# A change to a kernel

A Trainium2 kernel in raw Bass. Each change is traced through the code before it is run; then its result is given, and at the end why.

## The inputs

From the reference program:

~~~python
D_MODEL = 1024
BATCH = 1
SEQ = 256
DEPTH = 2
N_MIXERS = 2
PLE_DIM = 256
FFN_HIDDEN = ((8 * D_MODEL // 3 + 255) // 256) * 256
DA_HEADS = 8
DA_HEAD_DIM = D_MODEL // (2 * DA_HEADS)
Q_BLOCK = 128
NA_HEADS = 16
NA_HEAD_DIM = D_MODEL // NA_HEADS
GRID_W = 64
NA_KR = 8
NA_KC = 16
NORM_EPS = 1e-6
SUBLN_EPS = 1e-5
DEPTH_2 = 1
N_META = 16
D_MIX = D_MODEL
HEAD_DIM = 64
D_ATTN = D_MIX // 2
N_ATTN_HEADS = D_ATTN // HEAD_DIM
D_CONV = D_MIX - D_ATTN
N_CONV_GROUPS = D_CONV // HEAD_DIM
CONV_WIDTH = 3
D_FF = 4 * D_MODEL
EPS = 1e-5
NEG_INF = -1e30
D_IN_PROJ = 3 * D_ATTN + N_ATTN_HEADS + 3 * D_CONV
_drawn_inputs = setup_inputs
def setup_inputs(seed=0):
    out = dict(first_inputs(seed))
    for name, value in second_inputs(seed + 1).items():
        if name != "x":
            out[name + "_2"] = value
    return out
def setup_inputs(seed=0):
    import zlib
    import numpy as np
    out = dict(_drawn_inputs(seed))
    spreads = {}
    factors = {'norm_ple': 4.416,
     'da_lambda_k1': 8.0,
     'da_lambda_q2': 8.0,
     'out_norm_g_2': 3.834,
     'norm_mlp_g_2': 3.586,
     'final_norm_g_2': 2.697}
    for name, (base, spread) in spreads.items():
        noise = np.random.default_rng([zlib.crc32(name.encode()), seed]).standard_normal(out[name].shape)
        drawn = base * np.exp(spread * noise) if base else spread * noise
        out[name] = __import__('jax').numpy.asarray(drawn.astype(out[name].dtype))
    for name, factor in factors.items():
        out[name] = (out[name] * factor).astype(out[name].dtype)
    return out
~~~

## The kernel

This version passes the check below. Parts that the changes do not touch are left out, as marked.

~~~python
import math
from contextlib import ExitStack
import concourse.bass as bass
from concourse import mybir
ALU = mybir.AluOpType
ACT = mybir.ActivationFunctionType
F32 = mybir.dt.float32
F32R = mybir.dt.float32r
I32 = mybir.dt.int32
AX_X = mybir.AxisListType.X
P = 128
D = 1024
S = 256
TB = S // P
# ... lines 15 to 20 stand in the diff
LAYERS = 2
FFN = 2816
# ... lines 23 to 27 left out
MASKED = -1e30
GRID = 64
# ... lines 30 to 35 stand in the diff
        self.place = {k: n + 1 for n, k in enumerate(keys)}
        assert len(self.place) == len(keys)
    def nth(self, *key):
        return self.place[key]
def two_blocks_kernel(nc, t, out):
    ctx = ExitStack()
    with ctx:
        def sb(name, shape, dt=F32):
            return ctx.enter_context(nc.sbuf_tensor(name, shape, dt))
# ... lines 45 to 47 left out
        def add_cols(w, n0, halves=(0, 1)):
            wv = w.rearrange("(k p) n -> p k n", p=P)
            for kh in halves:
                units.append([(0, 512, wv[:, 4 * kh:4 * kh + 4, n0:n0 + 512])])
# ... lines 52 to 58 left out
        first = {}
        ffn_shape = {}
        for l in range(LAYERS):
            wqkv = t["da_w_qkv"][0] if l == 0 else t["na_w_qkv"][0]
            wo = t["da_w_o"][0] if l == 0 else t["na_w_o"][0]
# ... lines 64 to 71 left out
            n_it = FFN // 256
# ... lines 73 to 87 left out
        for part in "qkvbcu":
            first["in", part] = len(units)
# ... lines 90 to 103 stand in the diff
                add_rows(t["w_ff2_2"][0], 4 * (j - 1) + 2)
        NU = len(units)
        raw = sb("raw", [P, RAW, UNIT])
        wh = sb("wh", [P, RING, UNIT], F32R)
# ... lines 108 to 115 stand in the diff
        k_reg = kb_reg[:, 0:2176]
        b_reg = kb_reg[:, 2176:2176 + 16 * NEAR]
        v_reg = sb("v_reg", [P, 2048])
        ah = sb("ah", [P, 1024], F32R)
        al = sb("al", [P, 1024], F32R)
        p_in = sb("p_in", [P, 512])
        prob = sb("prob", [P, 3, 512])
        pt = sb("pt", [P, 2, 512])
        ident = sb("ident", [P, P])
# ... lines 125 to 131 left out
        r_sq = sb("r_sq", [P, 6, 2])
# ... lines 133 to 145 left out
        bank = [ctx.enter_context(nc.psum_tensor(f"bank{i}", [P, 512], F32)) for i in range(8)]
        q_t = q_reg[:, :].rearrange("p (g s) -> p g s", g=8)
        k_t = k_reg[:, 0:2048].rearrange("p (g s) -> p g s", g=8)
        pp = k_reg[:, 0:2048].rearrange("p (b n) -> p b n", b=TB)
# ... lines 150 to 152 left out
        e_s = q_reg[:, 0:1024].rearrange("p (b n) -> p b n", b=TB)
        a_s = v_reg[:, 0:1024].rearrange("p (b n) -> p b n", b=TB)
# ... lines 155 to 186 left out
        wf_h = ah[:, :].rearrange("p (k m) -> p k m", k=KD)
        wf_l = al[:, :].rearrange("p (k m) -> p k m", k=KD)
# ... lines 189 to 195 stand in the diff
        TURNS = []
# ... lines 197 to 203 stand in the diff
        for n in NORMS:
            if n == "fin1":
# ... lines 206 to 213 stand in the diff
        ATT = [(l, i) for l in range(3) for i in range(16)]
        ITS = [(l, j, b) for l in range(3) for j in range(ffn_shape[l][0]) for b in range(2)]
# ... lines 216 to 218 left out
        s_used = sem("unit_used")
        sumsq = Order(sem("sumsq"), SQ)
        normed = Order(sem("normed"), NRM)
        rooted = Order(sem("rooted"), [(n,) for n in LATER if n != "mix1"])
        turned = Order(sem("turned"), TURNS)
        turned_hi = Order(sem("turned_hi"), TURNS)
        turned_lo = Order(sem("turned_lo"), TURNS)
# ... lines 226 to 228 left out
        diag_ready = Order(sem("diag_ready"), [("mix1",), ("mix2",)])
        r_spread = Order(sem("r_spread"), [("mix1",), ("mix2",)])
        r_ready = Order(sem("r_ready"), [("mix1",), ("mix2",)])
# ... lines 232 to 243 left out
        heads = Order(sem("heads"), [(0, c, b) for c in range(2) for b in range(2)] + [(2, 1), (2, 0)])
        emb_turned = Order(sem("emb_turned"), [(l,) for l in range(2)])
        emb_hi = Order(sem("emb_hi"), [(l,) for l in range(2)])
        emb_lo = Order(sem("emb_lo"), [(l,) for l in range(2)])
        pp_done = Order(sem("pp_done"), [(l,) for l in range(2)])
# ... lines 249 to 262 stand in the diff
        act_a = Order(sem("act_a"), ITS)
        a_turned = Order(sem("a_turned"), ITS)
        a_hi = Order(sem("a_hi"), ITS)
        a_lo = Order(sem("a_lo"), ITS)
# ... lines 267 to 301 left out
        def used(eng, u):
            eng.wait_ge(s_used, u + 1)
        def wait(eng, order, *key):
            eng.wait_ge(order.sem, order.nth(*key))
        def turn_bank(name, b, c):
            if (name, c) == ("att2", 1):
                return bank[2 + b]
# ... lines 309 to 314 stand in the diff
        @block.sync
        def _(sp):
            for b in range(TB):
                sp.dma_start(h[:, b, :], t["x"][0].rearrange("(b p) n -> p b n", p=P)[:, b, :]).then_inc(s_x[b], 16)
            for i in range(NU):
                if i >= RAW:
                    sp.wait_ge(s_lo, i - RAW + 1)
                dst = raw[:, i % RAW, :]
                dst = dst.rearrange("p (k n) -> p k n", n=1024 if units[i][0][1] == 1024 else 512)
                for c0, c1, src in units[i]:
                    sp.dma_start(dst[:, :, c0:c1], src).then_inc(s_raw[i % RAW], 16)
            for b in range(TB):
                wait(sp, normed, "fin2", b, 1)
# ... lines 328 to 335 left out
        def _(pool):
# ... lines 337 to 428 left out
        def _(act):
# ... lines 430 to 443 left out
            def square(name, b, c, junk, src=h):
                i = 4 * NORMS.index(name) + 2 * b + c
                nc.scalar.activation(junk, src[:, b, 512 * c:512 * c + 512], ACT.Square, scale=D ** -0.5,
                                     accum_out=stat[:, i:i + 1]).then_inc(sumsq.sem, 1)
            def squares_and_turns(stage, name, c):
                for b in range(TB):
                    i = 2 * c + b
                    wait(act, added, stage, c, b)
                    square(name, b, c, prob[:, i, :] if i < 3 else pt[:, 0, :])
                    turn_hi(name, b, c)
            def turn_hi(name, b, c):
                wait(act, turned, name, b, c)
                nc.scalar.activation(xh[:, 4 * c:4 * c + 4, tok(b)],
                                     turn_bank(name, b, c)[:, :].rearrange("p (k s) -> p k s", k=4),
                                     ACT.Copy).then_inc(turned_hi.sem, 1)
# ... lines 459 to 463 left out
            act.dma_start(meta_gain, t["norm_mix_g_2"][0].partition_broadcast(META)).then_inc(s_meta, 16)
# ... lines 465 to 473 left out
            act.wait_ge(s_meta, 32)
            nc.scalar.activation(meta_n, meta_s, ACT.Square, scale=D ** -0.5,
# ... lines 476 to 482 stand in the diff
            def attention_step(l, s):
                if s < 16:
# ... lines 485 to 513 left out
                if l == 0 and 0 <= e < 16 and e % 4 == 3:
                    g = e // 4
                    wait(act, valued, 0, e)
                    nc.scalar.activation(hn[:, :, 256 * g:256 * g + 256],
                                         bank[7][:, :].rearrange("p (b n) -> p b n", b=TB), ACT.Copy).then_inc(o_out0.sem, 1)
# ... lines 519 to 523 left out
                    for b in range(TB):
                        for m in range(2):
                            at, col = P * (2 * b + m), 4 * b + 2 * (g % 2) + m
# ... lines 527 to 529 left out
            def spread_root(name, src):
                wait(act, r_spread, name)
                nc.scalar.activation(r_cols[:, META:T], src[:, 0:S], ACT.Copy).then_inc(r_ready.sem, 1)
            def feed_forward(l):
                n_it, kt, dn = ffn_shape[l]
                name = f"ffn{l}"
# ... lines 536 to 543 stand in the diff
                            wait(act, rooted, name)
                        if b == 0:
                            wait(act, up_done, l, j)
# ... lines 547 to 556 stand in the diff
                        wait(act, a_turned, l, j, b)
                        nc.scalar.activation(ah[:, 0:256 * kt].rearrange("p (k s) -> p k s", s=S)[:, :, b * P:(b + 1) * P],
                                             bank[6 + b][:, 0:kt * P].rearrange("p (k s) -> p k s", s=P),
                                             ACT.Copy).then_inc(a_hi.sem, 1)
                split_to(first["down", l, n_it - 1] + dn + 3)
            for l in range(LAYERS):
# ... lines 563 to 583 left out
                nc.scalar.activation(ah[:, 512:1024], bank[6][:, :], ACT.Copy).then_inc(emb_hi.sem, 1)
# ... lines 585 to 603 left out
                def pp_out(b):
                    if b == 0:
                        if l == 0:
                            act.wait_ge(s_near, 16)
                        wait(act, pp_done, l)
# ... lines 609 to 619 stand in the diff
                for n in range(2):
# ... lines 621 to 624 left out
                    for b in range(TB):
                        if n == 0:
                            wait(act, rooted, name)
                        if b == 0:
                            wait(act, summed, f"gt{l}", n)
                        else:
                            used(act, u + 1)
# ... lines 632 to 638 stand in the diff
                        at = 512 * (2 * n + b)
                        square("mix1" if l == 0 else "fin1", b, n, q_reg[:, at:at + 512])
                    if l == 1:
                        for b in range(TB):
                            wait(act, normed, "fin1", b, n)
                            at = 2 * T + 512 * (2 * n + b)
# ... lines 645 to 652 left out
            nc.scalar.activation(f_e, f_e, ACT.Exp, scale=-1.0).then_inc(s_fe, 1)
# ... lines 654 to 691 left out
            for c in range(2):
                for b in range(TB):
                    wait(act, added, "dn2", c, b)
                    square("fin2", b, c, hn[:, b, 512 * c:512 * c + 512])
        @block.tensor
        def _(pe):
            def unit(u):
                pe.wait_ge(s_lo, u + 1)
                return wh[:, u % RING, :], wl[:, u % RING, :]
            def three(dst, lhs, rhs, start, stop):
                (lh, ll), (rh, rl) = lhs, rhs
                nc.tensor.matmul(dst, lh, rh, start=start, stop=False, skip_group_check=True)
                nc.tensor.matmul(dst, lh, rl, start=False, stop=False, skip_group_check=True)
                return nc.tensor.matmul(dst, ll, rh, start=False, stop=stop, skip_group_check=True)
            def x_of(k, cols):
                return xh[:, k, cols], xl[:, k, cols]
# ... lines 708 to 724 stand in the diff
                        need(name, b, kh)
# ... lines 726 to 737 stand in the diff
                for m in range(4):
                    cleared = shared and m % 2 == 1
                    for k in range(4):
                        ins = three(dst(m), (w_hi[:, k, m * P:(m + 1) * P], w_lo[:, k, m * P:(m + 1) * P]),
                                    x_of(4 * kh + k, cols), kh == 0 and k == 0 and not cleared,
# ... lines 743 to 750 stand in the diff
            def spread_root(name, dst):
                wait(pe, diag_ready, name)
                pe.wait_ge(s_ident, 3)
                nc.tensor.matmul(dst[:, 0:S], ones[:, :], diag, start=True, stop=True).then_inc(r_spread.sem, 1)
            def pair(first_bank):
                return lambda m: bank[first_bank + m // 2][:, 256 * (m % 2):256 * (m % 2) + 256]
            def attention_step(l, s):
                if s < 16:
# ... lines 759 to 769 left out
                    else:
# ... lines 771 to 774 left out
                        dst = bank[4 + s % 2]
                        nc.tensor.matmul(dst[:, 0:n], minus[:, g, :], f_c[:, 0:n], start=True, stop=False).then_inc(s_pe, 1)
# ... lines 777 to 802 left out
                if 0 <= i < 16:
# ... lines 804 to 809 left out
                    if l == 0:
                        dst = bank[7][:, 256 * b + P * (g % 2):256 * b + P * (g % 2) + P]
# ... lines 812 to 814 left out
                    elif l == 1:
                        for m in range(2):
                            hd = 2 * g + m
                            dst = bank[7][:, 256 * b + 64 * (hd % 4):256 * b + 64 * (hd % 4) + 64]
# ... lines 819 to 822 left out
                    else:
                        dst = bank[7][:, 256 * b + 64 * (g % 4):256 * b + 64 * (g % 4) + 64]
# ... lines 825 to 827 left out
                        ins = nc.tensor.matmul(dst, pt[0:META, b, 256:384], v_meta[:, 64 * g:64 * g + 64],
                                               start=False, stop=True)
                    ins.then_inc(valued.sem, 1)
# ... lines 831 to 873 stand in the diff
                    ins = nc.tensor.transpose(bank[6][:, META * k:META * k + META], meta_n[:, k * P:(k + 1) * P],
                                              ident[0:META, 0:META])
                ins.then_inc(turned.sem, 1)
            pe.wait_ge(s_ident, 1)
            for l in range(LAYERS):
# ... lines 879 to 885 stand in the diff
                        if i >= 2:
                            wait(pe, (q_ready, k_ready, v_ready)[(i - 2) % 3], l, (i - 2) // 3)
# ... lines 888 to 896 stand in the diff
                        if l == 0 and i == 0:
# ... lines 898 to 914 left out
                def wo_units(kh):
                    for n in range(2):
                        yield from tokens_unit(first["wo", l] + 2 * kh + n, kh, (bank[n], bank[2 + n]), f"att{l}", 0, 1,
                                               signal=summed.sem)
                def head_turns(c):
                    for b in range(TB):
                        if l == 0:
                            wait(pe, heads, 0, c, b)
# ... lines 923 to 934 left out
                run(tokens_unit(first["wo", l] + 2, 1, (bank[0], bank[2]), f"att{l}", 0, 1, signal=summed.sem))
                last = tokens_unit(first["wo", l] + 3, 1, (bank[1], bank[3]), f"att{l}", 0, 1, signal=summed.sem)
# ... lines 937 to 941 left out
                w_hi, w_lo = (w.rearrange("p (k n) -> p k n", k=2) for w in unit(first["pp", l]))
# ... lines 943 to 969 stand in the diff
                if kh == 0:
                    spread_root("mix2", bank[2])
            pe.wait_ge(s_wf, 2)
            for k in range(KD):
                ins = three(bank[3][:, 0:T], (wf_h[:, k, :], wf_l[:, k, :]), x_of(k, every), k == 0, k == KD - 1)
            ins.then_inc(s_fdone, 1)
# ... lines 976 to 982 stand in the diff
                for i, part in enumerate("bcu"):
# ... lines 984 to 999 left out
            for s in range(SLOTS - 2, 19):
                attention_step(2, s)
                if s == 14:
                    pe.wait_ge(s_y, 1)
                    for b in range(TB):
                        for m in range(4):
                            ins = nc.tensor.transpose(bank[b][:, m * P:(m + 1) * P], y_s[:, m, b * P:(b + 1) * P],
                                                      ident[:, :])
                    ins.then_inc(s_yturned, 1)
                if s == 17:
# ... lines 1010 to 1023 stand in the diff
            own = [0]
# ... lines 1025 to 1029 left out
            def split_to(n):
                while split[0] < min(n, NU):
                    i = split[0]
                    dve.wait_ge(s_hi, i + 1)
                    nc.vector.tensor_tensor(wl[:, i % RING, :], raw[:, i % RAW, :],
                                            wh[:, i % RING, :].bitcast(F32), ALU.subtract).then_inc(s_lo, 1)
# ... lines 1036 to 1048 left out
            def gain_there(i):
                if i == 0:
                    dve.wait_ge(s_gain_first, 16)
                else:
# ... lines 1053 to 1059 stand in the diff
                r_ = rstd[:, 2 * i:2 * i + 2]
                inv_root(r_, root_x[:, :])
                return r_
            def first_root(b, eps):
                wait(dve, sumsq, "mix0", b, 1)
# ... lines 1065 to 1068 left out
            def norm(name, b, r_):
# ... lines 1070 to 1072 left out
                for c in range(2):
                    cols = slice(512 * c, 512 * c + 512)
                    nc.vector.scalar_tensor_tensor(out=hn[:, b, cols], in0=h[:, b, cols],
                                                   scalar=r_, in1=gains[:, i % 2, cols], op0=ALU.mult,
# ... lines 1077 to 1083 stand in the diff
                                        ALU.mult).then_inc(normed.sem, 1)
            def late_roots(name, eps, factor):
                i = LATER.index(name)
# ... lines 1087 to 1094 left out
            def turn_lo(name, b, c):
                wait(dve, turned_hi, name, b, c)
                dst = (slice(None), slice(4 * c, 4 * c + 4), tok(b))
                nc.vector.tensor_tensor(xl[dst], turn_bank(name, b, c)[:, :].rearrange("p (k s) -> p k s", k=4),
                                        xh[dst].bitcast(F32), ALU.subtract).then_inc(turned_lo.sem, 1)
            def turns_lo(name, c):
# ... lines 1101 to 1107 stand in the diff
                                                bank[2 * b + n][:, :], ALU.add).then_inc(added.sem, 1)
# ... lines 1109 to 1116 stand in the diff
                        wait(dve, summed, stage, n)
                    else:
                        used(dve, units_of[n])
                return done
# ... lines 1121 to 1169 left out
            def head_norms(c):
                if c == 0:
                    dve.wait_ge(s_small, 16 * 7)
                for b in range(TB):
                    for m in range(4):
                        dst = hn[:, b, 512 * c + P * m:512 * c + P * (m + 1)]
                        at = 8 * c + 4 * b + m
                        ins = nc.vector.scalar_tensor_tensor(out=dst, in0=dst, scalar=hst[:, at:at + 1],
                                                             in1=sub_gain[:, :], op0=ALU.mult, op1=ALU.mult)
                    ins.then_inc(heads.sem, 1)
# ... lines 1180 to 1187 left out
            def second_head_norms(c, gain):
                for b in range(TB):
                    half = hn[:, b, 512 * c:512 * c + 512]
                    dst = half.rearrange("p (h d) -> p h d", h=8)
# ... lines 1192 to 1196 left out
                ins.then_inc(heads.sem, 1)
            def feed_forward(l):
                n_it, kt, dn = ffn_shape[l]
                name = f"ffn{l}"
                i_ = LATER.index(name)
# ... lines 1202 to 1223 stand in the diff
                        wait(dve, a_hi, l, j, b)
                        v = (slice(None), slice(None), slice(b * P, (b + 1) * P))
                        nc.vector.tensor_tensor(al[:, 0:256 * kt].rearrange("p (k s) -> p k s", s=S)[v],
                                                bank[6 + b][:, 0:kt * P].rearrange("p (k s) -> p k s", s=P),
                                                ah[:, 0:256 * kt].bitcast(F32).rearrange("p (k s) -> p k s", s=S)[v],
                                                ALU.subtract).then_inc(a_lo.sem, 1)
                u = first["down", l, n_it - 1] + dn
                split_to(u + 3)
                def done(n, b):
                    if (n, b) == (1, 1):
                        used(dve, u - 1)
                    else:
                        wait(dve, summed, f"dn{l}", n, b)
# ... lines 1237 to 1244 left out
            wait(dve, sumsq, "meta", 0, 0)
            dve.wait_ge(s_meta, 32)
            link(nc.vector.tensor_scalar(stat[0:META, 40:41], stat[0:META, 40:41], EPS_2, None, ALU.add))
            inv_root(rstd[0:META, 20:21], stat[0:META, 40:41])
            nc.vector.scalar_tensor_tensor(out=meta_n, in0=meta_s, scalar=rstd[0:META, 20:21], in1=meta_gain,
# ... lines 1250 to 1257 stand in the diff
                                                     scale=1.0, scalar=0.0, op0=ALU.mult, op1=ALU.add,
                                                     accum_out=lam[:, m:m + 1])
# ... lines 1260 to 1270 left out
            nc.vector.tensor_scalar(lam[:, 0:1], lam[:, 2:3], lam[:, 3:4], LAM_INIT, ALU.subtract, ALU.add).then_inc(s_lamr, 1)
# ... lines 1272 to 1441 left out
            for s in range(SLOTS - 2, 19):
# ... lines 1443 to 1469 left out
                if s == 17:
                    turns_lo("att2", 1)
            second_head_stats(0, head_s)
# ... lines 1473 to 1479 stand in the diff
                norm("fin2", b, r_[:, b:b + 1])
LAM_INIT = 0.8 - 0.6 * math.exp(-0.3 * 0)
LATER = ["ffn0", "ple0", "mix1", "ffn1", "ple1", "ffn2"]
# ... lines 1483 to 1497 left out
~~~

## The check

Each version is built for the chip and then run in the instruction-level simulator with its race detector on. The run must end, and the outputs must be finite and agree with the reference within bounds. A version can fail by a data race, a semaphore race, a deadlock, NaN or inf, wrong values, a read of memory that it has not written, or a refusal by the build. The simulator fills memory that was never written with NaN and refuses most reads of bytes that still belong to an earlier tile. The race detector takes semaphore waits and drains, with what follows from them, as order. Queue order serves between TensorE's matmuls and transposes, except in the row-tile case below; on another engine it does not order a compute instruction's write after an earlier compute instruction's read, whatever the distance. It also counts as data races, when nothing orders them, two engines on one PSUM bank and 32-partition quadrant, reads included; two matmuls from different row tiles of one tiling mode into one bank and quadrant; and two Pool instructions in which different Q7 cores both read or both write the same 16 partitions, the cores being counted from each operand's start partition. A wait on an engine's compute instruction covers its earlier compute instructions. Most reads of SBUF or PSUM bytes last written under another tensor's name are refused, padding included.

## Change 1, to the kernel above

~~~diff
--- before.py
+++ after.py
@@ -15,6 +15,8 @@
 META = 16
 T = META + S
 KD = D // P
+X0 = 64
+XP = X0 + S
 UNIT = 2048
 RAW = 4
 RING = 4
@@ -30,6 +32,8 @@
 KR, KC = 8, 16
 NEAR = 384
 RUN = 5 * 31 + 64
+def halves(name):
+    return (1, 0) if name in ("wo2", "ffn2") else (0, 1)
 class Order:
     def __init__(self, sem, keys):
         self.sem = sem
@@ -90,14 +94,14 @@
             add_cols(w_in, col_of[part])
         first["wo", 2] = len(units)
         for kh in (1, 0):
-            for n in range(2):
+            for n in halves("wo2"):
                 add_cols(t["w_out_2"][0], n * 512, (kh,))
         n_it = FF2 // 512
         ffn_shape[2] = (n_it, 4, 2)
         for j in range(n_it + 1):
             if j < n_it:
                 first["up", 2, j] = len(units)
-                add_cols(t["w_ff1_2"][0], j * 512)
+                add_cols(t["w_ff1_2"][0], j * 512, halves("ffn2") if j == 0 else (0, 1))
             if j >= 1:
                 first["down", 2, j - 1] = len(units)
                 add_rows(t["w_ff2_2"][0], 4 * (j - 1))
@@ -108,8 +112,8 @@
         wl = sb("wl", [P, RING, UNIT], F32R)
         h = sb("h", [P, TB, D])
         hn = sb("hn", [P, TB, D])
-        xh = sb("xh", [P, KD, T], F32R)
-        xl = sb("xl", [P, KD, T], F32R)
+        xh = sb("xh", [P, KD, XP], F32R)
+        xl = sb("xl", [P, KD, XP], F32R)
         gains = sb("gains", [P, 2, D])
         q_reg = sb("q_reg", [P, 2048])
         kb_reg = sb("kb_reg", [P, 2176 + 16 * NEAR])
@@ -189,7 +193,7 @@
         meta_s = k_reg[0:META, 0:D]
         meta_n = k_reg[0:META, D:2 * D]
         def tok(b):
-            return slice(META + b * P, META + (b + 1) * P)
+            return slice(X0 + b * P, X0 + (b + 1) * P)
         NORMS = ["mix0", "ffn0", "ple0", "mix1", "ffn1", "ple1", "fin1", "mix2", "ffn2", "fin2"]
         BC = [(b, c) for b in range(2) for c in range(2)]
         CB = [(b, c) for c in range(2) for b in range(2)]
@@ -197,7 +201,7 @@
         for l in range(3):
             TURNS += [(f"mix{l}", *k) for k in CB] + ([("meta", 0, 0)] if l == 0 else [])
             TURNS += [(f"att{l}", b, c) for c in ((0, 1) if l < 2 else (1, 0)) for b in range(2)]
-            TURNS += [(f"ffn{l}", *k) for k in CB]
+            TURNS += [(f"ffn{l}", b, c) for c in halves(f"ffn{l}") for b in range(2)]
             if l < 2:
                 TURNS += [(f"ple{l}", *k) for k in CB]
         SQ, NRM = [], []
@@ -206,8 +210,9 @@
                 SQ += [(m, b, c) for c in range(2) for m in ("fin1", "mix2") for b in range(2)]
                 NRM += [(m, b, c) for c in range(2) for b in range(2) for m in ("fin1", "mix2")]
             elif n != "mix2":
-                SQ += [(n, *k) for k in (BC if n == "mix0" else CB)]
-                NRM += [(n, *k) for k in (CB if n in LATER else BC)]
+                cb = [(b, c) for c in halves(n) for b in range(2)]
+                SQ += [(n, *k) for k in (BC if n == "mix0" else cb)]
+                NRM += [(n, *k) for k in (cb if n in LATER else BC)]
             if n == "mix0":
                 SQ.append(("meta", 0, 0))
                 NRM.append(("meta", 0, 0))
@@ -249,14 +254,15 @@
         pp_ready = Order(sem("pp_ready"), [(l, b) for l in range(2) for b in range(2)])
         SUMS = []
         for l in range(3):
-            SUMS += [(f"wo{l}", 0), (f"wo{l}", 1), (f"dn{l}", 0, 0), (f"dn{l}", 0, 1), (f"dn{l}", 1, 0)]
+            SUMS += [(f"wo{l}", n) for n in halves(f"wo{l}")]
+            SUMS += [(f"dn{l}", 0, 0), (f"dn{l}", 0, 1), (f"dn{l}", 1, 0)]
             SUMS += [(f"gt{l}", 0), (f"gt{l}", 1)] if l < 2 else []
         summed = Order(sem("summed"), SUMS)
         gate_e = Order(sem("gate_e"), [(l, n, b) for l in range(2) for n in range(2) for b in range(2)])
         RES = []
         for l in range(3):
             for stage in ("wo", "dn", "gt")[:3 if l < 2 else 2]:
-                RES += [(f"{stage}{l}", n, b) for n in range(2) for b in range(2)]
+                RES += [(f"{stage}{l}", n, b) for n in halves(f"{stage}{l}") for b in range(2)]
         added = Order(sem("added"), RES)
         up_done = Order(sem("up_done"), [(l, j) for l in range(3) for j in range(ffn_shape[l][0])])
         act_e = Order(sem("act_e"), ITS)
@@ -309,6 +315,10 @@
             if name in ("att0", "att1") and c == 0:
                 return bank[b]
             return bank[6 + b]
+        def up_bank(l, j, b):
+            return bank[2 * b + halves(f"ffn{l}")[0]] if j == 0 else bank[4 + b]
+        def pp_bank(b, n):
+            return bank[4 + n] if b == 0 else bank[2 * n]
         SLOTS = 12
         GROUP = (4, 4, 8)
         block = ctx.enter_context(nc.Block())
@@ -476,7 +486,7 @@
                                  accum_out=stat[0:META, 40:41]).then_inc(sumsq.sem, 1)
             split_to(4)
             wait(act, turned, "meta", 0, 0)
-            nc.scalar.activation(xh[:, :, 0:META], bank[6][:, 0:P].rearrange("p (k s) -> p k s", k=KD),
+            nc.scalar.activation(xh[:, :, X0 - META:X0], bank[6][:, 0:P].rearrange("p (k s) -> p k s", k=KD),
                                  ACT.Copy).then_inc(turned_hi.sem, 1)
             act.wait_ge(s_lamr, 1)
             nc.scalar.activation(lam[:, 2:4], lam[:, 0:2], ACT.Exp).then_inc(s_lamr, 1)
@@ -536,8 +546,8 @@
                 for j in range(n_it):
                     u = first["up", l, j]
                     if j == 0:
-                        squares_and_turns(f"wo{l}", name, 0)
-                        squares_and_turns(f"wo{l}", name, 1)
+                        for c in halves(name):
+                            squares_and_turns(f"wo{l}", name, c)
                     split_to(u + 2 + 3)
                     for b in range(TB):
                         if j == 0:
@@ -547,10 +557,10 @@
                         else:
                             used(act, u + 1)
                         if l < 2:
-                            ins = nc.scalar.activation(e_s[:, b, 0:256], bank[4 + b][:, 0:256], ACT.Tanh,
+                            ins = nc.scalar.activation(e_s[:, b, 0:256], up_bank(l, j, b)[:, 0:256], ACT.Tanh,
                                                        scale=r_half[:, LATER.index(name), b:b + 1])
                         else:
-                            ins = nc.scalar.activation(e_s[:, b, :], bank[4 + b][:, :], ACT.Relu)
+                            ins = nc.scalar.activation(e_s[:, b, :], up_bank(l, j, b)[:, :], ACT.Relu)
                         ins.then_inc(act_e.sem, 1)
                     split_to(u + 2 + (dn if j else 0) + 3)
                     for b in range(TB):
@@ -609,11 +619,11 @@
                     else:
                         used(act, first["pp", l])
                     for n in range(2):
-                        ins = nc.scalar.activation(pp[:, b, 512 * n:512 * n + 512], bank[4 + n][:, :], ACT.Copy, scale=0.5)
+                        ins = nc.scalar.activation(pp[:, b, 512 * n:512 * n + 512], pp_bank(b, n)[:, :], ACT.Copy, scale=0.5)
                     ins.then_inc(pp_ready.sem, 1)
-                pp_out(0)
                 wait(act, sumsq, f"ffn{l}", 1, 1)
                 squares_and_turns(f"dn{l}", name, 0)
+                pp_out(0)
                 pp_out(1)
                 squares_and_turns(f"dn{l}", name, 1)
                 split_to(first["gate", l] + 4)
@@ -632,7 +642,7 @@
                             wait(act, sumsq, name, 1, 1)
                         if n == 1:
                             wait(act, added, f"gt{l}", 0, b)
-                        nc.scalar.activation(prob[:, b, :], bank[2 * b if n == 0 else 4 + b][:, :], ACT.Tanh,
+                        nc.scalar.activation(prob[:, b, :], bank[2 * b + 1 if n == 0 else 4 + b][:, :], ACT.Tanh,
                                              scale=r_half[:, LATER.index(name), b:b + 1]).then_inc(gate_e.sem, 1)
                     for b in range(TB):
                         wait(act, added, f"gt{l}", n, b)
@@ -708,17 +718,19 @@
             def need(name, b, c):
                 wait(pe, turned_lo, name, b, c)
             def turn(name, b, c):
-                if c == 1 and not name.startswith("att"):
-                    need(name, b, 0)
+                if c == halves(name)[1] and not name.startswith("att"):
+                    need(name, b, 1 - c)
                 for k in range(4):
                     ins = nc.tensor.transpose(turn_bank(name, b, c)[:, k * P:(k + 1) * P],
                                               hn[:, b, (4 * c + k) * P:(4 * c + k + 1) * P], ident[:, :])
                 ins.then_inc(turned.sem, 1)
+            def norm_turn(name, b, c):
+                wait(pe, normed, name, b, c)
+                turn(name, b, c)
             def norm_turns(name, c):
                 for b in range(TB):
-                    wait(pe, normed, name, b, c)
-                    turn(name, b, c)
-            def tokens_unit(u, kh, banks, name, first_kh, last_kh, cols=(tok(0), tok(1)), signal=None):
+                    norm_turn(name, b, c)
+            def tokens_unit(u, kh, banks, name, first_kh, last_kh, cols=(tok(0), tok(1)), signal=None, fine=False):
                 w_hi, w_lo = (w.rearrange("p (k n) -> p k n", k=4) for w in unit(u))
                 for b, c in enumerate(cols):
                     if name and b < TB:
@@ -726,12 +738,14 @@
                     for k in range(4):
                         ins = three(banks[b][:, :], x_of(4 * kh + k, c), (w_hi[:, k, :], w_lo[:, k, :]),
                                     kh == first_kh and k == 0, kh == last_kh and k == 3)
+                        if fine and k < 3:
+                            yield
                     if b == len(cols) - 1:
                         ins.then_inc(s_used, 1)
                     elif b == 0 and kh == last_kh and signal:
                         ins.then_inc(signal, 1)
                     yield
-            def features_unit(u, kh, dst, shared, cols, name):
+            def features_unit(u, kh, dst, shared, cols, name, fine=False):
                 w_hi, w_lo = (w.rearrange("p (k n) -> p k n", k=4) for w in unit(u))
                 for b in range(TB):
                     need(name, b, kh)
@@ -743,8 +757,12 @@
                                     kh == 1 and k == 3)
                     if m == 3:
                         ins.then_inc(s_used, 1)
-                    if m % 2 == 1:
+                    if fine or m % 2 == 1:
                         yield
+            def first_unit(steps, name, spots):
+                for at, _ in enumerate(steps):
+                    if at in spots:
+                        norm_turn(name, spots.index(at), halves(name)[1])
             def run(steps):
                 for _ in steps:
                     pass
@@ -831,43 +849,52 @@
             def feed_forward(l):
                 n_it, kt, dn = ffn_shape[l]
                 name = f"ffn{l}"
-                for j in range(n_it + 1):
+                def a_turn(j, b):
+                    wait(pe, act_a, l, j, b)
+                    if j >= 1:
+                        wait(pe, a_lo, l, j - 1, b)
+                    for k in range(kt):
+                        ins = nc.tensor.transpose(bank[6 + b][:, k * P:(k + 1) * P],
+                                                  a_s[:, b, k * P:(k + 1) * P], ident[:, :])
+                    ins.then_inc(a_turned.sem, 1)
+                def up(j, at):
+                    banks = [up_bank(l, j, b) for b in range(TB)]
+                    order = halves(name) if j == 0 else (0, 1)
+                    return tokens_unit(first["up", l, j] + at, order[at], banks, name, *order, signal=up_done.sem,
+                                       fine=(j, at) == (0, 0))
+                for b in range(TB):
+                    wait(pe, added, f"wo{l}", halves(name)[0], b)
+                first_unit(up(0, 0), name, (1, 4))
+                run(up(0, 1))
+                for j in range(1, n_it + 1):
                     if j < n_it:
-                        if j >= 1:
+                        if j >= 2:
                             for b in range(TB):
                                 wait(pe, act_a, l, j - 1, b)
-                        u = first["up", l, j]
-                        run(tokens_unit(u, 0, (bank[4], bank[5]), name, 0, 1, signal=up_done.sem))
-                        if j == 0:
-                            norm_turns(name, 1)
-                        run(tokens_unit(u + 1, 1, (bank[4], bank[5]), name, 0, 1, signal=up_done.sem))
-                    if j >= 1:
-                        for d in range(dn):
-                            w_hi, w_lo = (w.rearrange("p (k n) -> p k n", k=2) for w in unit(first["down", l, j - 1] + d))
-                            last = j == n_it and d == dn - 1
-                            parts = [(b, k, n) for b in range(TB) for k in range(2) for n in range(2)]
-                            if last:
-                                parts = [(b, k, n) for n in range(2) for b in range(TB) for k in range(2)]
-                            for at, (b, k, n) in enumerate(parts):
-                                if d == 0:
-                                    wait(pe, a_lo, l, j - 1, b)
-                                cols = slice(S * (2 * d + k) + b * P, S * (2 * d + k) + (b + 1) * P)
-                                ins = three(bank[2 * b + n][:, :], (ah[:, cols], al[:, cols]),
-                                            (w_hi[:, k, 512 * n:512 * n + 512], w_lo[:, k, 512 * n:512 * n + 512]),
-                                            j == 1 and d == 0 and k == 0, last and k == 1)
-                                if at == 7:
-                                    ins.then_inc(s_used, 1)
-                                elif last and k == 1:
-                                    ins.then_inc(summed.sem, 1)
-                    if j < n_it:
-                        for b in range(TB):
-                            wait(pe, act_a, l, j, b)
-                            if j >= 1:
+                        run(up(j, 0))
+                        if j == 1:
+                            for b in range(TB):
+                                a_turn(0, b)
+                        run(up(j, 1))
+                    for d in range(dn):
+                        w_hi, w_lo = (w.rearrange("p (k n) -> p k n", k=2) for w in unit(first["down", l, j - 1] + d))
+                        last = j == n_it and d == dn - 1
+                        parts = [(b, k, n) for b in range(TB) for k in range(2) for n in range(2)]
+                        if last:
+                            parts = [(b, k, n) for n in range(2) for b in range(TB) for k in range(2)]
+                        for at, (b, k, n) in enumerate(parts):
+                            if d == 0:
                                 wait(pe, a_lo, l, j - 1, b)
-                            for k in range(kt):
-                                ins = nc.tensor.transpose(bank[6 + b][:, k * P:(k + 1) * P],
-                                                          a_s[:, b, k * P:(k + 1) * P], ident[:, :])
-                            ins.then_inc(a_turned.sem, 1)
+                            cols = slice(S * (2 * d + k) + b * P, S * (2 * d + k) + (b + 1) * P)
+                            ins = three(bank[2 * b + n][:, :], (ah[:, cols], al[:, cols]),
+                                        (w_hi[:, k, 512 * n:512 * n + 512], w_lo[:, k, 512 * n:512 * n + 512]),
+                                        j == 1 and d == 0 and k == 0, last and k == 1)
+                            if at == 7:
+                                ins.then_inc(s_used, 1)
+                            elif last and k == 1:
+                                ins.then_inc(summed.sem, 1)
+                            if j < n_it and d == dn - 1 and at % 4 == 3:
+                                a_turn(j, b)
             def meta_turn():
                 wait(pe, normed, "meta", 0, 0)
                 for k in range(KD):
@@ -879,7 +906,7 @@
                 mix = f"mix{l}"
                 if l == 0:
                     norm_turns(mix, 0)
-                x_cols = slice(META, T)
+                x_cols = slice(X0, XP)
                 def qkv_units(c):
                     for part in range(3):
                         i = 3 * c + part
@@ -888,9 +915,9 @@
                         u = first["qkv", l, c, part]
                         b0 = 2 * (i % 2)
                         for kh in range(2):
-                            if i == 0 and kh == 1:
-                                norm_turns(mix, 1)
-                            if part < 2:
+                            if i == 0 and kh == 0:
+                                first_unit(features_unit(u, 0, pair(b0), True, x_cols, mix, fine=True), mix, (1, 2))
+                            elif part < 2:
                                 yield from features_unit(u + kh, kh, pair(b0), True, x_cols, mix)
                             else:
                                 yield from tokens_unit(u + kh, kh, (bank[b0], bank[b0 + 1]), mix, 0, 1)
@@ -943,27 +970,27 @@
                 for b in range(TB):
                     if b == 1:
                         norm_turns(name, 0)
-                        wait(pe, pp_ready, l, 0)
                     for n in range(2):
                         for k in range(2):
                             cols = slice(512 + S * k + b * P, 512 + S * k + (b + 1) * P)
-                            ins = three(bank[4 + n][:, :], (ah[:, cols], al[:, cols]),
+                            ins = three(pp_bank(b, n)[:, :], (ah[:, cols], al[:, cols]),
                                         (w_hi[:, k, 512 * n:512 * n + 512], w_lo[:, k, 512 * n:512 * n + 512]),
                                         k == 0, k == 1)
                     ins.then_inc(pp_done.sem if b == 0 else s_used, 1)
                 norm_turns(name, 1)
                 for n in range(2):
+                    if n == 1:
+                        wait(pe, pp_ready, l, 0)
                     for kh in range(2):
                         steps = tokens_unit(first["gate", l] + 2 * n + kh, kh,
-                                            (bank[0], bank[2]) if n == 0 else (bank[4], bank[5]),
+                                            (bank[1], bank[3]) if n == 0 else (bank[4], bank[5]),
                                             name, 0, 1, signal=summed.sem)
                         if n == 1 and kh == 1:
                             next(steps)
                             norm_turns(f"mix{l + 1}", 0)
                         run(steps)
-            every, x_cols = slice(0, T), slice(META, T)
-            run(features_unit(first["in", "q"], 0, pair(0), True, x_cols, "mix2"))
-            norm_turns("mix2", 1)
+            every, x_cols = slice(X0 - META, XP), slice(X0, XP)
+            first_unit(features_unit(first["in", "q"], 0, pair(0), True, x_cols, "mix2", fine=True), "mix2", (1, 2))
             run(features_unit(first["in", "q"] + 1, 1, pair(0), True, x_cols, "mix2"))
             for kh in range(2):
                 run(features_unit(first["in", "k"] + kh, kh, lambda m: bank[4 + m][:, 0:T], False, every, "mix2"))
@@ -976,7 +1003,7 @@
             wait(pe, q_scaled, 2, 0)
             for kh in range(2):
                 run(tokens_unit(first["in", "v"] + kh, kh, (bank[0], bank[1], bank[2]), "mix2", 0, 1,
-                                (tok(0), tok(1), slice(0, P))))
+                                (tok(0), tok(1), slice(X0 - META, X0 - META + P))))
             wait(pe, k_ready, 2, 0)
             pe.wait_ge(s_consts2, 2)
             def bcu_units():
@@ -1010,14 +1037,18 @@
                     wait(pe, heads, 2, 1)
                     for b in range(TB):
                         turn("att2", b, 1)
-            for n in range(2):
-                run(tokens_unit(first["wo", 2] + n, 1, (bank[n], bank[n + 2]), "att2", 1, 0))
-            wait(pe, heads, 2, 0)
-            for b in range(TB):
-                turn("att2", b, 0)
-            for n in range(2):
-                run(tokens_unit(first["wo", 2] + 2 + n, 0, (bank[n], bank[n + 2]), "att2", 1, 0, signal=summed.sem))
-            norm_turns("ffn2", 0)
+            wo_banks = [(bank[n], bank[n + 2]) for n in halves("wo2")]
+            run(tokens_unit(first["wo", 2], 1, wo_banks[0], "att2", 1, 0))
+            for at, _ in enumerate(tokens_unit(first["wo", 2] + 1, 1, wo_banks[1], "att2", 1, 0, fine=True)):
+                if at == 4:
+                    wait(pe, heads, 2, 0)
+                    for b in range(TB):
+                        turn("att2", b, 0)
+            run(tokens_unit(first["wo", 2] + 2, 0, wo_banks[0], "att2", 1, 0, signal=summed.sem))
+            last = tokens_unit(first["wo", 2] + 3, 0, wo_banks[1], "att2", 1, 0, signal=summed.sem)
+            next(last)
+            norm_turns("ffn2", halves("ffn2")[0])
+            run(last)
             feed_forward(2)
         @block.vector
         def _(dve):
@@ -1053,7 +1084,7 @@
                     dve.wait_ge(s_gain[i % 2], 16 * ((i + 1) // 2))
             def row_roots(name, eps):
                 i = NORMS.index(name)
-                wait(dve, sumsq, name, 1, 1)
+                wait(dve, sumsq, name, 1, halves(name)[1])
                 parts = stat[:, 4 * i:4 * i + 4].rearrange("p (b c) -> p b c", b=TB)
                 link(nc.vector.scalar_tensor_tensor(out=root_x[:, :], in0=parts[:, :, 0], scalar=eps, in1=parts[:, :, 1],
                                                     op0=ALU.add, op1=ALU.add))
@@ -1077,7 +1108,7 @@
                                                    op1=ALU.mult).then_inc(normed.sem, 1)
             def scale_half(name, b, c, src=h, dst=hn):
                 i = NORMS.index(name)
-                if b == 0 and c == 0:
+                if b == 0 and c == halves(name)[0]:
                     gain_there(i)
                 cols = slice(512 * c, 512 * c + 512)
                 nc.vector.tensor_tensor(dst[:, b, cols], src[:, b, cols], gains[:, i % 2, cols],
@@ -1101,7 +1132,8 @@
                 for b in range(TB):
                     turn_lo(name, b, c)
             def add_scale(stage, name, done):
-                for n in range(2):
+                first_n, last_n = halves(stage)
+                for n in (first_n, last_n):
                     for b in range(TB):
                         done(n, b)
                         nc.vector.tensor_tensor(h[:, b, 512 * n:512 * n + 512], h[:, b, 512 * n:512 * n + 512],
@@ -1109,8 +1141,8 @@
                         if name:
                             wait(dve, added, stage, n, b)
                             scale_half(name, b, n)
-                        if stage in ("wo0", "wo1") and (n, b) == (1, 0):
-                            turns_lo(name, 0)
+                        if stage in ("wo0", "wo1", "wo2") and (n, b) == (last_n, 0):
+                            turns_lo(name, first_n)
             def done_half(stage, units_of):
                 def done(n, b):
                     if b == 0:
@@ -1202,22 +1234,20 @@
                 for j in range(n_it):
                     u = first["up", l, j]
                     if j == 0:
-                        if l == 2:
-                            turns_lo(name, 0)
-                        turns_lo(name, 1)
+                        turns_lo(name, halves(name)[1])
                         late_roots(name, EPS if l < 2 else EPS_2, 0.5 if l < 2 else 1.0)
                     split_to(u + 2 + (1 if j == 0 else 3))
                     for b in range(TB):
                         wait(dve, act_e, l, j, b)
                         if l < 2:
                             link(nc.vector.scalar_tensor_tensor(out=e_s[:, b, 256:512], in0=e_s[:, b, 0:256], scalar=1.0,
-                                                                in1=bank[4 + b][:, 0:256], op0=ALU.add, op1=ALU.mult))
+                                                                in1=up_bank(l, j, b)[:, 0:256], op0=ALU.add, op1=ALU.mult))
                             nc.vector.scalar_tensor_tensor(out=a_s[:, b, 0:256], in0=e_s[:, b, 256:512],
-                                                           scalar=r_sq[:, i_, b:b + 1], in1=bank[4 + b][:, 256:512],
+                                                           scalar=r_sq[:, i_, b:b + 1], in1=up_bank(l, j, b)[:, 256:512],
                                                            op0=ALU.mult, op1=ALU.mult).then_inc(act_a.sem, 1)
                         else:
                             nc.vector.scalar_tensor_tensor(out=a_s[:, b, :], in0=e_s[:, b, :],
-                                                           scalar=r_sq[:, i_, b:b + 1], in1=bank[4 + b][:, :],
+                                                           scalar=r_sq[:, i_, b:b + 1], in1=up_bank(l, j, b)[:, :],
                                                            op0=ALU.mult, op1=ALU.mult).then_inc(act_a.sem, 1)
                     split_to(u + 2 + (dn if j else 0) + 3)
                     for b in range(TB):
@@ -1250,8 +1280,8 @@
                                            op0=ALU.mult, op1=ALU.mult).then_inc(normed.sem, 1)
             split_to(4)
             wait(dve, turned_hi, "meta", 0, 0)
-            nc.vector.tensor_tensor(xl[:, :, 0:META], bank[6][:, 0:P].rearrange("p (k s) -> p k s", k=KD),
-                                    xh[:, :, 0:META].bitcast(F32), ALU.subtract).then_inc(turned_lo.sem, 1)
+            nc.vector.tensor_tensor(xl[:, :, X0 - META:X0], bank[6][:, 0:P].rearrange("p (k s) -> p k s", k=KD),
+                                    xh[:, :, X0 - META:X0].bitcast(F32), ALU.subtract).then_inc(turned_lo.sem, 1)
             dve.wait_ge(s_lamv, 64)
             for m in range(2):
                 ins = nc.vector.tensor_tensor_reduce(out=lam_out, in0=lams[:, 2 * m, :], in1=lams[:, 2 * m + 1, :],
@@ -1473,7 +1503,7 @@
             second_head_norms(0, head_g)
             turns_lo("att2", 0)
             split_to(first["wo", 2] + 2 + 4)
-            add_scale("wo2", "ffn2", done_half("wo2", [first["wo", 2] + 2, first["wo", 2] + 3]))
+            add_scale("wo2", "ffn2", done_half("wo2", [first["wo", 2] + 2 + halves("wo2").index(n) for n in range(2)]))
             feed_forward(2)
             r_ = row_roots("fin2", EPS_2)
             for b in range(TB):
~~~

### Trace

1. Inventory, in diff order.
   - `X0 = 64` and `XP = 320` are new, and so is module-level `halves(name)`.
   - The `w_out_2` and first `w_ff1_2` units change order.
   - `xh`/`xl` grow from 272 to 320 columns and `tok` moves.
   - `TURNS`, `SQ`, `NRM`, `SUMS` and `RES` are reordered for wo2/ffn2.
   - `up_bank` and `pp_bank` are new. The meta columns become 48:64.
   - ACT: loops over halves, reads the new banks, moves `pp_out(0)`, and the gate tanh reads bank 1/3.
   - PE: `turn`, `norm_turn`, `fine`, `first_unit`, a rewritten `feed_forward`, the pp/gate banks, the layer 2 slices and the wo2 sequence.
   - DVE: `row_roots`, `scale_half`, `add_scale`, ffn reads, meta lo, and `units_of` for wo2.

2. Does the parameter `halves` of `add_cols` shadow the function? Only inside `add_cols`. The call evaluates `halves("ffn2")` outside it and passes (1, 0), so kh 1 is appended first.

3. Space: each of `xh`/`xl` gains 8*48*4 = 1536 bytes, 3072 together. Printed tensors in bytes: raw/wh/wl 98304, h/hn 16384, xh/xl 20480, gains 8192, q_reg 8192, kb_reg 33280, v_reg 8192, ah/al 8192, p_in 2048, prob 6144, pt 4096, ident 512. The sum is 214016, against about 212992 for the 208 KiB that the Trainium skill's SBUF page calls usable and 229376 active. The old printed sum is 210944, and the tensors of lines 125 to 145 are mostly left out. Any 2048 bytes among them would put the passing version above 208 KiB too. The total cannot be formed, so this stays a residual risk.

4. Are xh columns 0..47 ever read? `every` is slice(48, 320), 272 wide, matching `[:, 0:T]`. The third v operand is 48:176, meta plus 112 tokens, as 0:128 was. Meta writes are 48:64 in both `xh` and `xl`. No printed read touches 0..47.

5. wo2 order. Units are +0 (kh1,n1), +1 (kh1,n0), +2 (kh0,n1), +3 (kh0,n0). `wo_banks` is [(1,3),(0,2)], which is bank[2b+n] as DVE adds it. Signals come from +2 then +3, and `SUMS` lists (wo2,1),(wo2,0). `units_of` gives n=0 → +3 and n=1 → +2. All agree.

6. wo2 banks. att2 c=1 was turned in banks 2 and 3. Unit +0 writes bank 3 only after `need("att2",1,1)`, and bank 2 is written in +1, after both needs. The y transposes in banks 0 and 1 precede the `heads` (2,1) wait; their readers stand in left-out lines. Banks 6 and 7 take att2 c=0 after `heads` (2,0), as before. ffn2 c=1 turns enter them after unit +2, whose two `need("att2",b,0)` cover both readers.

7. Can waiting for `heads` (2,0) inside unit +1 deadlock? DVE's printed tail runs stats, norms, `turns_lo`, then `split_to(first["wo", 2] + 6)`. Only that split needs used(wo+1), and it follows the heads increment. ACT's lines 654 to 691 are left out. The printed lines show no cycle.

8. Next, `norm_turns("ffn2", 1)` after `next(last)`. normed (ffn2,1,1) needs `used` of unit +2, already run. No need is asked, since c=1 is not `halves[1]`=0. DVE at (last_n=0, b=0) runs `turns_lo(name, 1)`. Its done is summed (wo2,0), raised by the first part of `last`. Progress is possible.

9. up(0,0): 8 yields, numbered 0..7. After 1 comes `norm_turn(name,0,c1)`; after 4 comes b=1. For l=0, the target banks 0 and 2 were read by the wo n=0 adds, and PE waits `added` (wo0,0,0),(wo0,0,1) first. For l=2 the banks are 1 and 3 with `added` (wo2,1,b). The concurrent DVE adds read the other pair. normed (ffn,1,c1) needs DVE to pass `turns_lo(first)`, which needs turned_hi of the first half, already turned. ACT does both halves before `split_to(u + 5)`, and that split needs used(u), reached without it.

10. Start flags: for l=2, j=0, `order` is (1,0), so kh 1 starts and kh 0 signals `up_done`. j≥1 uses (0,1). Interleaved transposes go to banks 6 and 7, outside the open accumulation banks, so by the skill's PSUM zero-region rule they clear nothing there.

11. j=1: up(1,0) writes banks 4/5 without waiting act_a(0), but j=0 output is in banks 0/2 or 1/3. `down` then starts in bank[2b+n] after `a_lo` (l,0,b). DVE's a_lo follows its act_a, its reads of wo, and through act_e the ACT read. That closes the bank reuse. up(1,0) needs the lo half of unit u+2, and DVE's `split_to(u+3)` precedes its act_e wait.

12. `a_turn(j, b)` inside the last down unit: at=3 is the last b=0 matmul, at=7 the last b=1. ACT overwrites only the b columns of `ah` after `a_turned` (j,b), so all PE reads of those columns are earlier. Bank 6+b is free by `a_lo` (j-1,b). Middle trip j=2, dn=2: ACT/DVE second splits reach unit u+6 and need used(u+2), the first down unit, while PE may be inside u+3. No cycle. Dn=1 needs used(u+1), also passed. At j=n_it there is no a_turn.

13. From j=2 on, up waits `act_a` (j-1,b) before reusing banks 4/5. e_s and a_s are rewritten only after a_turned/a_hi waits, so the earlier issue of up(1,0) does not expose them.

14. pp: b=0 goes to banks 4/5, b=1 to banks 0/2. Before b=1, `norm_turns(name, 0)` waits normed (ple,1,0), which follows both dn n=0 adds from banks 0 and 2. Gate n=0 writes banks 1/3 after `norm_turns(name, 1)`, past the n=1 adds. Gate n=1 writes 4/5 after `pp_ready` (l,0).

15. Removed wait before b=1: ACT now does the c=0 squares and turns, then `pp_out(0)`, then `pp_out(1)`. PE reaches the ple turns without ACT, so no circle. The next writers of banks 0/2 come in the next layer; gate kh=1 needed turned_lo (ple,b,1), which follows turned_hi, and ACT issued `pp_out(1)` earlier. Tanh reads of 1/3 are covered by normed of mix through `added` (gt,0,b). The DVE gate lines are left out; scale 0.5 with tanh reads as sigmoid, which needs no gate bank on DVE.

16. mix: `features_unit` fine yields 0..3 with turns after 1 and 2, in banks 6/7; `need(mix,b,0)` for both b is already met inside the unit. TURNS keeps CB. The consumer of `qkv_units` is left out; it gets two fewer yields.

17. Order keys: `SQ`, `NRM`, `RES` and `TURNS` for ffn2 all run c=1 then c=0, matching `squares_and_turns`, `scale_half` and `turns_lo`. `row_roots` waits key (1, 0), the last one. `late_roots` is partly left out; a fixed (1,1) there would be too early, but nothing printed shows it.

18. Weighing: no race, cycle or misindexing was found. The riskiest new access is up(0,0) writing the wo bank pair, closed by `wait(pe, added, f"wo{l}", halves(name)[0], b)`. Remaining doubts are the 3072 bytes and unseen ACT/DVE lines. The forecast is a pass.

Verdict before the run: it passes the check (chance of passing: 77 in 100).

### Result

The version passed the check. It also gave the right result on a Trainium2 chip.

## Why change 1 passed

A near version failed with a data race:

~~~text
PsumBankConflict: PSUM bank conflict (core 0): DVE READ(bank2) and the earlier PE WRITE(bank2) both use PSUM bank 2, partitions 0-31, and nothing orders them: the earlier instruction is PE instruction #4317 and engine DVE is only synchronized with PE instructions through #4298.
Prior Instruction I-7197 :  PE Matmult out=[dt.float32@bank2_set:[[512, 128], [1, 512]]] in=[dt.float32r@wh_set:[[8192, 128], [1, 512]], dt.float32r@xl_set+1472:[[2560, 128], [1, 128]]] start_tensor_calc=False stop_tensor_calc=False tile_size=(128, 128) tile_position=(0, 0) 
[cut]
~~~

From that version to this one (the hunks that bear on the fault; 2 others are left out):

~~~diff
--- before.py
+++ after.py
@@ -316,6 +316,6 @@
                 return bank[b]
             return bank[6 + b]
-        def up_bank(j, b):
-            return bank[2 * b] if j == 0 else bank[4 + b]
+        def up_bank(l, j, b):
+            return bank[2 * b + halves(f"ffn{l}")[0]] if j == 0 else bank[4 + b]
         def pp_bank(b, n):
             return bank[4 + n] if b == 0 else bank[2 * n]
@@ -859,5 +859,5 @@
                     ins.then_inc(a_turned.sem, 1)
                 def up(j, at):
-                    banks = [up_bank(j, b) for b in range(TB)]
+                    banks = [up_bank(l, j, b) for b in range(TB)]
                     order = halves(name) if j == 0 else (0, 1)
                     return tokens_unit(first["up", l, j] + at, order[at], banks, name, *order, signal=up_done.sem,
~~~

The tightest place is layer 2, where the order is reversed: wo2 finishes n=1 before n=0. `up(0, 0)` starts once `wait(pe, added, f"wo{l}", halves(name)[0], b)` holds, and that wait covers only the n=1 adds (banks 1 and 3). DVE may still be adding n=0, b=1 from bank 2. `return bank[2 * b + halves(f"ffn{l}")[0]] if j == 0 else bank[4 + b]` sends the up product to 1 and 3, the pair that was waited for.

The near version used `bank[2 * b] if j == 0`, which is right for layers 0 and 1 only. Its message shows a PE write to bank 2 from `xl_set+1472`. With 2560 elements per partition, 1472 = 4*320 + 192, which is k=4, `tok(1)`. That fits `up(0, 0)` of layer 2, first k of b=1. The count fits too: 12 matmuls for b=0, 4 transposes and 3 matmuls make 19 = 4317 - 4298, so 4298 is likely the last wo2 matmul. The DVE reader is likely the wo2 add for n=0, b=1; the message does not name it.

The rule, one PSUM bank and partition group for one engine at a time unless ordered, is in the message and in the Trainium skill's PSUM page. A chip run of the near version: not run.

The trace in hindsight. The forecast was right. Step 9 decided it, together with step 5: target banks 1 and 3 for layer 2, `added` for n=1, and "The concurrent DVE adds read the other pair". The near version's message confirms that this was the real risk.

One false step, step 3: "Any 2048 bytes among them would put the passing version above 208 KiB". 210944 + 2048 = 212992, exactly 208 KiB, so more than 2048 is needed. Its list of printed tensors also leaves out `r_sq = sb("r_sq", [P, 6, 2])`, another 48 bytes. The pass settles the space doubt: the tensors that step 3 lists make 214016 bytes and the build took them.

Steps 6, 7, 16 and 17 leaned on left-out lines, and step 15 guessed at the DVE gate lines. The pass settles for this program that they hide no deadlock or detected race.

To carry over. When a change reverses the order of two halves in one layer and reuses PSUM banks freed by the first half, check for each layer that the banks written are the ones whose reader's semaphore was waited for.
